# Two-layer transformer with gated feed-forward blocks and three attention head kinds

A Trainium2 kernel in Tile, and a series of changes to it. Each change is traced through the code, then its result is given.

The kernel first records its operations: `Kern` calls `Recorder.add`, which derives each op's dependencies from the boxes logged on every tile, and generators advanced by `tick` interleave norms, gates and bias work with the matmuls. `mm3` makes a float32 product from three TensorE matmuls on float32r high and low parts, mostly made by a ScalarE copy and a Vector subtraction. `ffn` runs its hidden tiles in halves of 12 and 10: `gate_up` writes the `hh` and `hl` tiles, and `product` reads them for the down projection. `schedule` then list-schedules the record on modelled engines, handing out 75 `slots`, 6 `big`, 8 `psum` and 24 `small` places. `issue` emits the ops in that order, with one single-buffer tag per place, and the tile framework adds the semaphores.

## The inputs

The reference program's inputs, by name, type and shape:

~~~text
x: float32 [1, 512, 1024]
positions: int32 [1, 512]
ffn1_norm: float32 [2, 1024]
ffn1_w_gate: float32 [2, 1024, 2816]
ffn1_w_up: float32 [2, 1024, 2816]
ffn1_w_down: float32 [2, 2816, 1024]
mix_norm: float32 [2, 1024]
w_in: float32 [2, 1024, 2208]
mla_q_norm: float32 [2, 384]
mla_w_uq: float32 [2, 384, 768]
mla_kv_norm: float32 [2, 256]
mla_w_ukv: float32 [2, 256, 1024]
diff_lambda_q1: float32 [2, 32]
diff_lambda_k1: float32 [2, 32]
diff_lambda_q2: float32 [2, 32]
diff_lambda_k2: float32 [2, 32]
diff_head_norm: float32 [2, 64]
w_out: float32 [2, 1024, 1024]
ffn2_norm: float32 [2, 1024]
ffn2_w_gate: float32 [2, 1024, 2816]
ffn2_w_up: float32 [2, 1024, 2816]
ffn2_w_down: float32 [2, 2816, 1024]
final_norm: float32 [1024]
~~~

## The kernel

This version passes the check below. Parts that the changes do not touch are left out, as marked.

~~~python
import heapq
import math
from contextlib import ExitStack
from functools import partial
import numpy as np
import concourse.bass as bass
import concourse.tile as tile
from concourse import mybir
F32 = mybir.dt.float32
F32R = mybir.dt.float32r
I32 = mybir.dt.int32
AF = mybir.ActivationFunctionType
ALU = mybir.AluOpType
AX = mybir.AxisListType
P = 128
D = 1024
S = 512
DEPTH = 2
DFF = 2816
KD = D // P
QC = S // P
NJ = DFF // P
NH = (12, 10)
HD = KD // 2
HS = S // 2
EPS = 1e-6
CUT = 288
A_SLOPE = [2.0 ** -(2 * i + 1) for i in range(4)]
C_SLOPE = [2.0 ** -(2 * i + 2) for i in range(4)]
BIG = 3.0e38
G_F1, G_MIX, G_F2, G_FIN, G_Q, G_KV, G_DH = 0, 16, 32, 48, 56, 62, 66
NG = 68
C_ID, C_BONES, C_ONES, C_INV, C_SGN, C_CSC, C_ASC = 0, 128, 256, 384, 385, 386, 388
NCONST = 390
class Base:
    def __init__(self, pool, shape, dtype, name, n):
        self.pool, self.shape, self.dtype, self.name, self.n = pool, list(shape), dtype, name, n
        self.log = []
        self.users = 0
        self.tile = self.place = None
class View:
    def __init__(self, base, box, shape, cuts, plain=True):
        self.base, self.box, self.shape, self.cuts, self.plain = base, box, shape, cuts, plain
    def __getitem__(self, idx):
        if not isinstance(idx, tuple):
            idx = (idx,)
        box, shape = list(self.box), []
        dim = 0
        for d, n in enumerate(self.shape):
            i = idx[d] if d < len(idx) else slice(None)
            if isinstance(i, int):
                lo, hi = i, i + 1
            else:
                lo, hi, _ = i.indices(n)
                shape.append(len(range(*i.indices(n))))
            if self.plain:
                a = self.dims[d] if hasattr(self, "dims") else d
                box[a] = (box[a][0] + lo, box[a][0] + hi)
        v = View(self.base, box, shape, self.cuts + [lambda t: t[idx]], self.plain)
        if self.plain:
            dims = self.dims if hasattr(self, "dims") else list(range(len(self.shape)))
            v.dims = [a for d, a in enumerate(dims) if not (d < len(idx) and isinstance(idx[d], int))]
            if any(isinstance(i, slice) and i.step not in (None, 1) for i in idx):
                v.plain = False
        return v
    def _same(self, cut, shape=None, plain=None):
        v = View(self.base, self.box, self.shape if shape is None else shape, self.cuts + [cut],
                 self.plain if plain is None else plain)
        if hasattr(self, "dims"):
            v.dims = self.dims
        return v
    def bitcast(self, dt):
        return self._same(lambda t: t.bitcast(dt))
    def rearrange(self, pattern, shape, **kw):
        return self._same(lambda t: t.rearrange(pattern, **kw), shape, False)
    def broadcast_to(self, shape):
        return self._same(lambda t: t.broadcast_to(shape), shape, False)
    def real(self):
        t = self.base.tile
        for c in self.cuts:
            t = c(t)
        return t
    def free(self):
        n = 1
        for s in self.shape[1:]:
            n *= s
        return n
class Rows:
    def __init__(self, n, tiles):
        self.n, self.tiles = n, tiles
    def __getitem__(self, idx):
        return self.tiles[idx[1] // self.n][(idx[0], idx[1] % self.n) + tuple(idx[2:])]
class Op:
    __slots__ = ("idx", "eng", "fn", "args", "kw", "dur", "lat", "reads", "writes", "deps", "waits", "outs",
                 "start", "end", "func", "prio", "bases", "hold", "who")
def overlap(a, b):
    return all(x[0] < y[1] and y[0] < x[1] for x, y in zip(a, b))
class Engine:
    def __init__(self, rec, name, nc_eng):
        self.rec, self.name, self.nc_eng = rec, name, nc_eng
    def __getattr__(self, what):
        fn = getattr(self.nc_eng, what)
        def record(*args, after=(), **kw):
            return self.rec.add(self.name, what, fn, args, kw, after)
        return record
SETS = {AF.Silu: 1, AF.Exp: 2, AF.Ln: 2, AF.Sin: 3}
HOP = {("PE", "ACT"): 140, ("PE", "DVE"): 140, ("ACT", "DVE"): 70, ("DVE", "ACT"): 70, ("ACT", "PE"): 205, ("DVE", "PE"): 200,
       ("POOL", "PE"): 90, ("ACT", "POOL"): 155, ("DVE", "POOL"): 145, ("POOL", "ACT"): 15, ("POOL", "DVE"): 15}
class Recorder:
    def __init__(self, nc, pools, sizes, window):
        self.nc = nc
        self.pools, self.sizes, self.window = pools, sizes, window
        self.ops = []
        self.n = 0
        self.hold = {}
        self.tensor = Engine(self, "PE", nc.tensor)
        self.vector = Engine(self, "DVE", nc.vector)
        self.scalar = Engine(self, "ACT", nc.scalar)
        self.gpsimd = Engine(self, "POOL", nc.gpsimd)
        self.sync = Engine(self, "DMA", nc.sync)
    def tile(self, pool, shape, dtype, name):
        self.n += 1
        b = Base(pool, shape, dtype, f"{name}_{self.n}", self.n)
        return View(b, [(0, s) for s in shape], list(shape), [])
    def cost(self, eng, what, args, kw, out):
        n = out.free() if isinstance(out, View) else 1
        psum = any(isinstance(a, View) and a.base.pool == "psum" for a in args[1:])
        if eng == "PE":
            if what == "transpose":
                return 107, 60
            return max(111, (n / 2.4) * (4 if args[1].base.dtype == F32 else 1) + 13), 60
        if eng == "DVE":
            if what in ("tensor_copy", "tensor_scalar") and not psum:
                return 62 + 0.53 * n, 60
            if what in ("tensor_reduce", "tensor_tensor_reduce"):
                n = max(n, args[1].free())
            return 65 + 1.155 * n + (64 if any(isinstance(a, View) and a.free() == 1 for a in args[1:]) else 0), 60
        if eng == "ACT":
            if what == "preload_act_table_set":
                return 1283, 0
            t = (55 if psum else 95) + 0.918 * n
            return t + (180 if "accum_out" in kw else 93 if isinstance(kw.get("scale"), View) else 0), 60
        if eng == "POOL":
            if what == "dma_start":
                return 900, 6500
            return (120 + 1.08 * n if what == "tensor_scalar" else 145 + 2.11 * n), 60
        return max(650, out.shape[0] * 4 * n / 360), 4500
    def add(self, eng, what, fn, args, kw, after):
        o = Op()
        o.idx, o.eng, o.fn, o.args, o.kw = len(self.ops), eng, fn, args, kw
        o.prio, o.hold = o.idx, self.hold
        views = [a for a in list(args) + list(kw.values()) if isinstance(a, View)]
        out = args[0] if args and isinstance(args[0], View) else None
        o.writes = [v for v in (out, kw.get("accum_out")) if v is not None]
        if eng == "DMA" and out is None:
            out = next(iter(views))
        o.reads = [v for v in views if not any(v is w for w in o.writes)] + list(after)
        o.dur, o.lat = self.cost(eng, what, args, kw, out)
        o.func = 2 if what == "preload_act_table_set" else SETS.get(args[2], 0) if what == "activation" else 0
        deps = set()
        for v in o.reads:
            for i, box, w in v.base.log:
                if w and overlap(box, v.box):
                    deps.add(i)
        for v in o.writes:
            for i, box, w in v.base.log:
                if overlap(box, v.box):
                    deps.add(i)
        o.bases = {v.base.n: v.base for v in o.reads + o.writes}
        for b in o.bases.values():
            b.users += 1
        for v in o.reads:
            v.base.log.append((o.idx, v.box, False))
        for v in o.writes:
            inside = lambda box: all(y[0] <= x[0] and x[1] <= y[1] for x, y in zip(box, v.box))
            v.base.log = [e for e in v.base.log if not inside(e[1])] if v.plain else v.base.log
            v.base.log.append((o.idx, v.box, True))
        o.deps = deps
        self.ops.append(o)
        return o
# ... lines 181 to 192 left out
    def schedule(self):
        ops = self.ops
        outs = [[] for _ in ops]
        waits = [0] * len(ops)
        ready = [0.0] * len(ops)
        for o in ops:
            waits[o.idx] = len(o.deps)
            for i in o.deps:
                outs[i].append(o.idx)
        load, first, last = self.spans()
        engines = ["PE", "ACT", "DVE", "POOL", "DMA"]
        free_at = {e: 0.0 for e in engines}
        queue = {e: [] for e in engines}
        left = {}
        room = dict(self.sizes)
        spare = {p: list(range(n)) for p, n in self.sizes.items()}
        events = [0.0]
        releases = []
        done = [False] * len(ops)
        oldest = 0
        table = 0
        order = []
        for o in ops:
            if not waits[o.idx]:
                heapq.heappush(queue[o.eng], (o.prio, o.idx))
        nleft = len(ops)
        t = 0.0
        while nleft:
            while releases and releases[0][0] <= t:
                _, k, pool, n = heapq.heappop(releases)
                room[pool] += 1
                spare[pool].append(n)
                load[pool][oldest:last[k] + 1] -= 1
            moved = True
            while moved:
                moved = False
                for e in engines:
                    if free_at[e] > t:
                        continue
                    q = queue[e]
                    put, pick = [], None
                    while q and len(put) < 96:
                        item = heapq.heappop(q)
                        i = item[1]
                        o = ops[i]
                        ok = ready[i] <= t and i < oldest + self.window[e]
                        if ok:
                            need = {}
                            for k, b in o.bases.items():
                                if k not in left and b.pool in room:
                                    need.setdefault(b.pool, []).append(first[k])
                            for p, fs in need.items():
                                f = max(fs)
                                most = load[p][oldest:f].max() if f > oldest else 0
                                if room[p] < len(fs) + o.hold.get(p, 0) or (f > oldest and most + len(fs) > self.sizes[p]):
                                    ok = False
                        if ok:
                            pick = o
                            break
                        put.append(item)
                    for item in put:
                        heapq.heappush(q, item)
                    if pick is None:
                        continue
                    o = pick
                    moved = True
                    dur = o.dur
                    if o.func:
                        if o.func != table and o.fn.__name__ != "preload_act_table_set":
                            dur += 1283
                        table = o.func
                    o.start, o.end = t, t + dur
                    free_at[e] = o.end
                    heapq.heappush(events, o.end)
                    done[o.idx] = True
                    nleft -= 1
                    order.append(o)
                    end = o.end + o.lat
                    for k, b in o.bases.items():
                        if k not in left:
                            left[k] = [b.users, 0.0]
                            if b.pool in room:
                                room[b.pool] -= 1
                                b.place = spare[b.pool].pop(0)
                                load[b.pool][oldest:first[k]] += 1
                        l = left[k]
                        l[0] -= 1
                        l[1] = max(l[1], end)
                        if not l[0] and b.pool in room:
                            heapq.heappush(releases, (l[1] + 100, k, b.pool, b.place))
                            heapq.heappush(events, l[1] + 100)
                    for i in outs[o.idx]:
                        waits[i] -= 1
                        r = end + HOP.get((o.eng, ops[i].eng), 0)
                        if ops[i].eng == o.eng and o.eng in ("PE", "DMA"):
                            r = o.end if o.eng == "PE" else end
                        ready[i] = max(ready[i], r)
                        if not waits[i]:
                            heapq.heappush(queue[ops[i].eng], (ops[i].prio, i))
                            heapq.heappush(events, ready[i])
# ... lines 293 to 305 left out
    def issue(self):
        for o in self.schedule():
            for b in o.bases.values():
                if b.tile is None:
                    kw = {} if b.place is None else {"tag": f"{b.pool}{b.place}"}
                    b.tile = self.pools[b.pool].tile(b.shape, b.dtype, name=b.name, **kw)
            real = lambda a: a.real() if isinstance(a, View) else a
            o.fn(*[real(a) for a in o.args], **{k: real(a) for k, a in o.kw.items()})
def slowly(steps, n):
    for _ in steps:
        for _ in range(n):
            yield
def finish(steps):
    while True:
        try:
            next(steps)
        except StopIteration as e:
            return e.value
class Kern:
    def __init__(self, ctx, tc, io, out):
        self.nc = tc
        self.io = io
        self.out = out
        self.n = 0
        self.nd, self.ba = [], [[] for _ in range(4)]
        self.running = []
    def name(self, s):
        self.n += 1
        return f"{s}_{self.n}"
    def slot(self, s, dt=F32, parts=P):
        return self.nc.tile("slots", [parts, S], dt, s)
    def pair(self, s):
        return self.slot(s + "h", F32R), self.slot(s + "l", F32R)
    def rows(self, s, shape, dt=F32R):
        n = 1
        for d in shape[2:]:
            n *= d
        n = min(S // n, shape[1])
        return Rows(n, [self.nc.tile("slots", [P, min(n, shape[1] - i)] + list(shape[2:]), dt, s)
                        for i in range(0, shape[1], n)])
    def bigt(self, s, shape, dt=F32):
        return self.nc.tile("big", shape, dt, s)
    def ps(self, s):
        return self.nc.tile("psum", [P, S], F32, s)
    def col(self, s, n=1):
        return self.nc.tile("small", [P, n], F32, s)
    def start(self, steps):
        self.running.append(steps)
    def tick(self):
        for g in list(self.running):
            if next(g, 1):
                self.running.remove(g)
    def ticking(self, steps):
        for _ in steps:
            self.tick()
    def settle(self):
        while self.running:
            self.tick()
    def stream(self, blocks):
        self.pieces = []
        self.loads = []
        for n, b in enumerate(blocks):
            at = len(self.pieces)
            if isinstance(b, tuple):
                bs = [[w[:, i // 2, HD * (i % 2):HD * (i % 2) + HD] for i in range(4)] for w in b]
                self.pieces += [(kind, b) for kind in "abcd" for b in bs]
                self.loads += [at + i for i in (0, 1, 4, 5, 2, 3, 6, 7)]
            else:
                self.pieces.append(("slow" if n in self.slow else "", b))
                self.loads.append(at)
        self.raw = {}
        self.halves = {}
        self.nload = self.nsplit = self.nget = 0
# ... lines 379 to 400 left out
    def split_piece(self, n):
# ... lines 402 to 409 left out
        hi, lo = (Rows(t.n, [self.nc.tile("slots", a.shape, F32R, s) for a in t.tiles]) for s in ("wh", "wl"))
# ... lines 411 to 414 left out
    def advance(self, ahead=1):
# ... lines 416 to 423 left out
        while self.nsplit < len(self.pieces) and self.nsplit < self.nget + 1 + (T["split"] if fold else ahead):
# ... lines 425 to 430 left out
            self.nsplit += 1
    def weight(self, ahead=1):
        self.advance(ahead)
        w = self.halves.pop(self.nget)
        self.raw.pop(self.nget - 6, None)
        self.nget += 1
        return w
    def mm3(self, ps, a, b, first, last, **kw):
        mm = partial(self.nc.tensor.matmul, **kw)
        mm(ps, a[0], b[0], start=first, stop=False)
        mm(ps, a[0], b[1], start=False, stop=False)
        mm(ps, a[1], b[0], start=False, stop=last)
    class Norm:
        pass
    def norm_chunk(self, nm, src, gain, last):
        nc = self.nc
        lo = None
        if gain is not None and nm.fold:
            self.start(self.norm_fold(nm, src, gain, nm.n))
            nm.n += 1
        elif gain is not None:
            lo = self.norm_split(nm, src, gain)
        sq = self.slot("sq")
        nc.scalar.activation(sq, src, AF.Square)
        yield
        if lo:
            lo()
        if nm.acc is None:
            nm.acc = sq
        else:
            nc.gpsimd.tensor_tensor(nm.acc, nm.acc, sq, ALU.add)
        if last:
            yield
            if nm.table:
                nc.scalar.preload_act_table_set("natural_log_exp_and_others", after=[nm.acc])
            nm.r = yield from self.rstd_steps(nm.acc, self.ones, nm.dim)
    def norm_split(self, nm, src, gain):
        nc = self.nc
        hi, lo = self.pair("xg")
        nc.scalar.activation(hi, src, AF.Copy, scale=gain)
        nm.xg.append((hi, lo))
        return lambda: nc.vector.scalar_tensor_tensor(lo, src, gain, hi.bitcast(F32), ALU.mult, ALU.subtract)
    def norm_fold(self, nm, src, gain, m):
        nc = self.nc
        left, right = slice(0, HS), slice(HS, S)
        g = self.slot("xg")
        nm.xg[m] = g
# ... lines 478 to 519 left out
        fac["T3"], fac["T4"] = (h[:, left], l[:, left]), (h[:, right], l[:, right])
    def new_norm(self, dim=D, table=False, fold=False):
        nm = Kern.Norm()
        nm.fold, nm.fac, nm.t, nm.plain, nm.n = fold, {}, {}, None, 0
        nm.xg, nm.acc, nm.r, nm.rc, nm.dim, nm.table = {} if fold else [], None, None, None, dim, table
        return nm
    def rstd_steps(self, acc, ones, dim, parts=P):
        nc = self.nc
        hi, lo = self.pair("ss")
# ... lines 529 to 545 left out
        return r
    def split_steps(self, src, s, scale=None, eng=None, into=None):
        hi, lo = into or (self.pair(s))
        nc = self.nc
# ... lines 550 to 571 left out
    def setup(self, blocks):
        nc, io = self.nc, self.io
        warm = self.slot("warm")
        nc.vector.memset(warm, 0.0)
        ps = self.ps("warm")
        for n in (S, S, P):
            nc.tensor.matmul(ps[:, 0:n], warm[:, 0:P], warm[:, 0:n], start=True, stop=True)
        self.gains = nc.tile("keep", [P, NG], F32, "gains")
        nm = self.new_norm(table=True, fold=True)
        self.stream(blocks)
        src = self.pieces[0][1]
        t, hi, lo = self.rows("wr", src.shape, F32), self.rows("wh", src.shape), self.rows("wl", src.shape)
        def part(i, c):
            a, h, l = (v.tiles[i][:, c] for v in (t, hi, lo))
            nc.sync.dma_start(a, src[:, HD * i + c.start:HD * i + c.stop])
            nc.scalar.copy(h, a)
            nc.vector.tensor_tensor(l, a, h.bitcast(F32), ALU.subtract)
        part(0, slice(0, 2))
        x = [self.slot("x") for _ in range(KD)]
        nm.plain = []
        for k in range(KD):
            nc.sync.dma_start(x[k], io["xT"][:, k, :])
            if k == 0:
                nc.sync.dma_start(self.gains, io["gains"])
            g = self.gains_cols(G_F1, k)
            xh, xl = self.pair("xg")
            nc.scalar.activation(xh, x[k], AF.Copy, scale=g)
            nc.vector.scalar_tensor_tensor(xl, x[k], g, xh.bitcast(F32), ALU.mult, ALU.subtract)
            nm.plain.append((xh, xl))
            if k == 0:
                part(0, slice(2, HD))
                part(1, slice(0, HD))
        self.raw[0], self.halves[0] = t, (hi, lo)
        cst = nc.tile("keep", [P, NCONST], F32, "cst")
        nc.sync.dma_start(cst, io["consts"])
        self.ident = cst[:, C_ID:C_ID + P]
        self.cst = cst
        rep = nc.tile("keep", [P, 256], F32R, "rep")
        nc.vector.tensor_copy(rep, cst[:, C_BONES:C_BONES + 256])
        self.bones = rep[:, 0:P]
        self.ones = rep[:, P:2 * P]
        for k in range(KD):
            self.start(self.norm_chunk(nm, x[k], None, k == KD - 1))
        def fold():
            for k in (0, 4, 1, 5, 2, 6, 3, 7):
                yield from self.norm_fold(nm, x[k], self.gains_cols(G_F1, k), k)
                yield
        self.start(fold())
        return nm
    def setup_angles(self):
        nc, io = self.nc, self.io
        cst = self.cst
        self.posr = nc.tile("keep", [P, S], I32, "posr")
        nc.sync.dma_start(self.posr, io["pos"].partition_broadcast(P))
        self.posc = nc.tile("keep", [P, QC], I32, "posc")
# ... lines 627 to 641 left out
        self.sinT = nc.tile("keep", [P, S], F32, "sinT")
        self.cosT = nc.tile("keep", [P, S], F32, "cosT")
# ... lines 644 to 646 left out
        nc.vector.tensor_tensor(kk, kk, kk, ALU.mult)
        nc.vector.tensor_scalar(self.cosT, kk, -2.0, 1.0, ALU.mult, ALU.add)
    def setup_bias(self, q):
        nc = self.nc
        d, f, nd = self.slot("di", I32), self.slot("df"), self.slot("nd")
        nc.gpsimd.tensor_tensor(d, self.posr, self.posc[:, q:q + 1].broadcast_to([P, S]), ALU.subtract)
        yield
        nc.vector.tensor_copy(f, d)
        nc.vector.scalar_tensor_tensor(nd, f, -1.0, f, ALU.mult, ALU.min)
        yield
        t = nc.tile("dram", [P, S], F32, f"nd{q}")
        nc.sync.dma_start(t, nd)
        self.nd.append(t)
        for h in range(4):
            b = self.slot("bi")
            nc.sync.dma_start(b, self.io["lncm"][h, :, q, :])
            yield
            nc.gpsimd.tensor_tensor(b, b, nd, ALU.add)
            t = nc.tile("dram", [P, S], F32, f"ba{h}_{q}")
            nc.sync.dma_start(t, b)
            self.ba[h].append(t)
    def setup_all(self):
        self.setup_angles()
        for q in range(QC):
            yield
            yield from self.setup_bias(q)
    def ffn_blocks(self, l, f):
        out = []
        for h, n in enumerate(NH):
            at = sum(NH[:h])
            for j in range(at, at + n, 2):
                w = [self.io["wgu"][l, f, j + i] for i in range(2)]
                out += [v[:, i] for v in w for i in range(2)] if (l, f, j) == (0, 0, 0) else [tuple(w)]
            for m in range(KD):
                out += [self.io["wdn"][l, f, m, :, k:min(k + 4, at + n)] for k in range(at, at + n, 4)]
        return out
    def product(self, ps, w, rhs, ks, first, last, i0=0):
        for k in ks:
            self.mm3(ps, (w[0][:, k - i0, :], w[1][:, k - i0, :]), rhs[k], k == first, k == last)
            if k % 2:
                self.tick()
    def folded(self, ps, ws, i, nm, fac, new):
        for n, w in enumerate(ws):
            for k in range(HD):
                while fac not in nm.fac.get(k, ()):
                    self.tick()
                self.mm3(ps[:, HS * n:HS * n + HS], (w[0][:, i, k, :], w[1][:, i, k, :]), nm.fac[k][fac],
                         new and n == k == 0, k == HD - 1, skip_group_check=not (new and n == 0))
            self.tick()
    def gate_up(self, nm, hi, lo, tiles, done):
        nc = self.nc
        r1, r7, r2 = (self.ps("gu") for _ in range(3))
        s1, s7, s2, ul, ur, tl = (self.slot(n) for n in ("s1", "s7", "s2", "u", "u", "t1"))
        two = lambda: [self.weight(), self.weight()]
        w = two()
        self.folded(r1, w, 0, nm, "11", True)
        nc.scalar.copy(s1, r1)
        self.folded(r7, w, 1, nm, "T3", True)
        nc.scalar.copy(s7, r7)
        w = two()
        self.folded(r1, w, 0, nm, "T2", False)
        nc.scalar.copy(s2, r1)
        self.folded(r7, w, 1, nm, "T4", False)
        nc.vector.tensor_tensor(ul, r7, s2, ALU.add)
        w = two()
        self.folded(r1, w, 0, nm, "T1", False)
        nc.vector.tensor_tensor(ur, r1, s7, ALU.add)
        self.folded(r2, w, 1, nm, "21", True)
        nc.vector.tensor_tensor(tl, r2, s1, ALU.add)
        w = two()
        self.folded(r1, w, 0, nm, "22", False)
        self.start(self.gate_steps(nm, (tl, r1), (ul, ur), hi, lo, tiles, done))
    def gate_steps(self, nm, t, u, hi, lo, tiles, done):
        nc = self.nc
        by_tile = lambda a: a.rearrange("p (j s) -> p j s", [P, 2, HS], j=2)
        while nm.r is None:
            yield
        tl, r1 = t
        tr = self.slot("t1")
        r = by_tile(nm.r)
        for h, (a, b) in reversed(list(enumerate(((tl, tl), (tr, r1))))):
            nc.vector.tensor_tensor(by_tile(a), by_tile(b), r[:, h:h + 1].broadcast_to([P, 2, HS]), ALU.mult)
        yield
        nc.scalar.activation(tl, tl, AF.Silu)
        nc.scalar.activation(tr, tr, AF.Silu)
        yield
        for h, a in enumerate((tl, tr)):
            nc.vector.scalar_tensor_tensor(a, u[h], -1.0, a, ALU.mult, ALU.mult)
        yield
        half = [slice(0, HS), slice(HS, S)]
        for h, a in enumerate((tl, tr)):
            nc.scalar.copy(hi[:, :, half[h]], by_tile(a))
        yield
        for h, a in enumerate((tl, tr)):
            nc.vector.tensor_tensor(lo[:, :, half[h]], by_tile(a), hi[:, :, half[h]].bitcast(F32), ALU.subtract)
        done.update(tiles)
    def gate_up_plain(self, nm, hi, lo):
        w = [self.weight()]
        pss = [self.ps("gu"), self.ps("gu")]
        self.product(pss[0], w[0], nm.plain, range(KD - 1), 0, KD - 1)
        w.append(self.weight())
        self.product(pss[1], w[1], nm.plain, range(KD - 1), 0, KD - 1)
        for g in range(2):
            self.product(pss[g], w[g], nm.plain, [KD - 1], 0, KD - 1)
        self.start(self.gate_steps_plain(nm, pss, hi, lo))
    def gate_steps_plain(self, nm, pss, hi, lo):
        nc = self.nc
        while nm.r is None:
            yield
        t = self.slot("t1")
        nc.vector.tensor_tensor(t, pss[0], nm.r, ALU.mult)
        yield
        nc.scalar.activation(t, t, AF.Silu)
        yield
        nc.vector.tensor_tensor(t, pss[1], t, ALU.mult)
        yield
        nc.scalar.copy(hi, t)
        yield
        nc.vector.tensor_tensor(lo, t, hi.bitcast(F32), ALU.subtract)
    def down_steps(self, nm, m, ps, x, after):
        nc = self.nc
        t = self.slot("dt")
        nc.vector.scalar_tensor_tensor(t, ps, 0.5, nm.r, ALU.mult, ALU.mult)
        nc.vector.tensor_tensor(x, x, t, ALU.add)
        if after is None:
            nc.sync.dma_start(self.xd[m], x)
            return
        self.x[m] = x
        yield
        yield from after(m)
    def ffn(self, nm, xs, after, task=None, final=None):
        nc = self.nc
        for half, nh in enumerate(NH):
            hh = [self.bigt("hh", [P, 4, S], F32R) for _ in range(3)]
            hl = [self.bigt("hl", [P, 4, S], F32R) for _ in range(3)]
            h = [(hh[k // 4][:, k % 4, :], hl[k // 4][:, k % 4, :]) for k in range(nh)]
            done = {0, 1} if nm.plain and half == 0 else set()
            for j in range(0, nh, 2):
                if j == 4 and task and half == 0:
                    self.start(slowly(task, 6))
                if nm.plain and half == j == 0:
                    self.gate_up_plain(nm, *h[0])
                    self.gate_up_plain(nm, *h[1])
                else:
                    self.gate_up(nm, hh[j // 4][:, j % 4:j % 4 + 2, :], hl[j // 4][:, j % 4:j % 4 + 2, :], (j, j + 1),
                                 done)
            if half == 1:
                nm.xg = nm.fac = nm.t = nm.plain = None
                xs = [self.xd[m] for m in range(KD)]
            x = {}
            def load_x(m):
                if m < KD:
                    x[m] = self.slot("x")
                    nc.sync.dma_start(x[m], xs[m])
            load_x(0)
            load_x(1)
            for m in range(KD):
                load_x(m + 2)
                if final and half == 1 and m == KD - 1:
                    self.x[m] = x[m]
                    final(h)
                    return
                ps = self.ps("dn")
                for c in range(0, nh, 4):
                    w = self.weight()
                    while not done.issuperset(range(c, min(c + 4, nh))):
                        self.tick()
                    self.product(ps, w, h, range(c, min(c + 4, nh)), 0, nh - 1, c)
                self.start(self.down_steps(nm, m, ps, x[m], after if half == 1 else None))
    def scores(self, terms, qc):
        ps = self.ps("sc")
        c = slice(qc * P, (qc + 1) * P)
        for i, (q, k) in enumerate(terms):
            self.nc.tensor.matmul(ps, q[:, c], k, start=i == 0, stop=i == len(terms) - 1)
        return ps
    def stack(self, s, parts):
        t = self.slot(s, F32R)
        n = 0
        for src in parts:
            m = src.shape[0]
            self.nc.sync.dma_start(t[n:n + m].bitcast(F32), src.bitcast(F32))
            n += m
        return t[0:n]
    def biased_max(self, ps, bias, scale):
        p, nm = self.slot("p"), self.col("nm")
        self.nc.vector.tensor_tensor_reduce(p, ps, bias, -scale, BIG, ALU.add, ALU.min, accum_out=nm)
        return p, p, nm, -1.0
    def plain_max(self, ps):
        nm = self.col("nm")
        self.nc.vector.tensor_reduce(nm, ps, AX.X, ALU.max, negate=True)
        return None, ps, nm, 1.0
    def exp(self, e):
        p, src, nm, scale = e
        if p is None:
            p = self.slot("p")
        s = self.col("s")
        self.nc.scalar.activation(p, src, AF.Exp, bias=nm, scale=scale, accum_out=s)
        return p, s
    def new_pt(self):
        return (self.bigt("pth", [P, QC, S], F32R), self.bigt("ptl", [P, QC, S], F32R))
    def turn(self, u, pt):
        nc = self.nc
        ps = self.ps("tr")
        for k in range(QC):
            c = slice(k * P, (k + 1) * P)
            nc.tensor.transpose(ps[:, c], u["p"][:, c], self.ident)
        c = slice(u["qc"] * P, (u["qc"] + 1) * P)
        u["t"] = (pt[0][:, :, c], pt[1][:, :, c], ps.rearrange("p (k c) -> p k c", [P, QC, P], k=QC))
    def turned_hi(self, u):
        hi, lo, src = u["t"]
        self.nc.scalar.copy(hi, src)
    def turned_lo(self, u):
        hi, lo, src = u["t"]
        self.nc.vector.tensor_tensor(lo, src, hi.bitcast(F32), ALU.subtract)
# ... lines 861 to 894 left out
    def project(self, nm, act, cols=P):
        w = self.weight()
        ps = self.ps("pj")
        for k in range(KD):
            self.mm3(ps[0:cols], (w[0][:, k, :], w[1][:, k, :]), nm.xg[k], k == 0, k == KD - 1)
            if k % 2:
                yield
        self.start(self.projected(nm, ps, act, cols))
    def projected(self, nm, ps, act, n):
        while nm.r is None:
            yield
        t = self.slot("pt")
        self.nc.vector.tensor_tensor(t[0:n], ps[0:n], nm.r[0:n], ALU.mult)
        yield
        yield from act(t)
# ... lines 910 to 943 left out
    def mix(self, l, nm, after):
# ... lines 945 to 948 left out
        def stack_c(t, side):
            def act(x):
                hl = yield from self.split_steps(x, "cs", self.cst[:, C_CSC + t:C_CSC + t + 1] if side == "q" else None)
                for i in range(4):
                    hi, lo = (a[32 * i:32 * i + 32] for a in hl)
                    cb[side, 4 * t + i] = self.stack("c" + side, (hi, hi, lo) if side == "q" else (hi, lo, hi))
                    if i % T["grp"] == T["grp"] - 1:
                        for _ in range(T["yst"]):
                            yield
            return act
        def stack_a(t, side):
            def act(x):
                hl = yield from self.split_steps(x, "as", self.cst[:, C_ASC + t:C_ASC + t + 1] if side == "q" else None)
                for i in range(2):
                    hi, lo = (a[64 * i:64 * i + 64] for a in hl)
                    if side == "q":
                        ab["q", 2 * t + i] = self.stack("aq", (hi, lo))
                    else:
                        ab["kh", 2 * t + i] = self.stack("ah", (hi, hi))
                        ab["kl", 2 * t + i] = self.stack("al", (lo, lo))
                    yield
            return act
        nq, nkv = self.new_norm(384), self.new_norm(256)
        def keep_norm(n, base, t, last):
            return lambda x: self.norm_chunk(n, x, g[:, base + t:base + t + 1], last)
        self.start(self.rcol_steps(nm))
# ... lines 975 to 979 left out
        def values(w, n, cols, t):
            ps = self.ps("pv")
            c = slice(t * P, (t + 1) * P)
            for k in range(KD):
                hi, lo = w[k // n]
                self.mm3(ps[:, 0:cols], (nm.xg[k][0][:, c], nm.xg[k][1][:, c]), (hi[:, k % n, :], lo[:, k % n, :]),
                         k == 0, k == KD - 1)
                if k % 3 == 2:
                    yield
            self.start(valued(ps, va if cols > 256 else vc, t))
# ... lines 990 to 1005 left out
        for t in range(QC):
            self.ticking(values(w, 4, 256, t))
        def fill():
            yield from self.project(nm, stack_c(1, "q"))
            yield from self.project(nm, stack_c(1, "k"))
# ... lines 1011 to 1062 left out
        def head_a(h):
            def load(u):
                u["b"] = self.slot("bias")
                nc.sync.dma_start(u["b"], self.ba[h][u["qc"]])
            def front(u):
                terms = [(ab["q", h], ab["kh", h]), (ab["q", h], ab["kl", h])]
                u["e"] = [self.biased_max(self.scores(terms, u["qc"]), u["b"], A_SLOPE[h])]
            return load, front
        def head_c(h):
            pr, odd = divmod(h, 2)
            def load(u):
                u["b"] = self.slot("bias")
                nc.sync.dma_start(u["b"], self.nd[u["qc"]])
            def front(u):
                u["e"] = []
                for c in range(2):
                    terms = [(cb["q", 2 * h + c], cb["k", 2 * h + c])]
                    u["e"].append(self.biased_max(self.scores(terms, u["qc"]), u["b"], C_SLOPE[h]))
            return load, front
# ... lines 1082 to 1138 left out
        def head_b(h):
            pr, odd = divmod(h, 2)
            def front(u):
                q, k = bt["qk", h]
                terms = [(q[i][0:96], k[j][0:96]) for i, j in ((0, 0), (0, 1), (1, 0))]
                u["e"] = [self.plain_max(self.scores(terms, u["qc"]))]
            return None, front
# ... lines 1146 to 1178 left out
        MO, EO, SO, LO = T["offs"]
# ... lines 1180 to 1220 left out
        def load_x(m):
            if m < KD:
                xs[m] = self.slot("x")
                nc.sync.dma_start(xs[m], self.xd[m])
        def add_steps(m, ps):
            nc.vector.tensor_tensor(xs[m], xs[m], ps, ALU.add)
            self.x[m] = xs[m]
            yield
            yield from after(m)
# ... lines 1230 to 1242 left out
    def run(self):
# ... lines 1244 to 1252 left out
        self.xd = [nc.tile("dram", [P, S], F32, f"xd{k}") for k in range(KD)]
        def follow(base, table, fold):
            nxt = self.new_norm(table=table, fold=fold)
            def after(m):
                nc.sync.dma_start(self.xd[m], self.x[m])
                yield from self.norm_chunk(nxt, self.x[m], g(base, m), m == KD - 1)
                self.x[m] = None
            return nxt, after
# ... lines 1261 to 1273 left out
    def finale(self, nm):
# ... lines 1275 to 1300 left out
        def final(h):
# ... lines 1302 to 1304 left out
            for i, hv in enumerate(halves):
# ... lines 1306 to 1320 left out
                nc.vector.scalar_tensor_tensor(nt[:, hv], ssq[:, hv], 1.0 / D, nt[:, hv], ALU.mult, ALU.mult)
                nc.vector.scalar_tensor_tensor(r[:, hv], nt[:, hv], 1.5, y[:, hv], ALU.add, ALU.mult)
            outs = [self.bigt("out", [P, 4, S]) for _ in range(2)]
            for hv in halves:
                for k in range(KD):
                    o, x = outs[k // 4][:, k % 4, hv], self.x[k][:, hv]
                    if k < last:
                        (nc.gpsimd if k in (0, 2) else nc.vector).tensor_tensor(o, x, r[:, hv], ALU.mult)
                    else:
                        nc.vector.scalar_tensor_tensor(o, x, gain[k], r[:, hv], ALU.mult, ALU.mult)
                    if k % 2:
                        nc.sync.dma_start(self.out[:, k - 1:k + 1, hv], outs[k // 4][:, k % 4 - 1:k % 4 + 1, hv])
        self.ffn(nm, self.xd, after, final=final)
    def gains_cols(self, base, k):
        return self.gains[:, base + k:base + k + 1]
T = {'load': 14, 'split': 4, 'plainload': 6, 'offs': (1, 3, 5, 6), 'fill': (3, 3, 3, 2, 2, 2, 1), 'v': 18, 'pairs': (22, 32, 40), 'tl': 1, 'po': 2, 'grp': 2, 'yst': 2, 'pool': (4, 5, 11, 17, 19, 21, 23, 25), 'cstt': 3, 'psc': 0, 'order': (0, 6, 1, 3, 7, 4, 2, 5)}
SIZES = {'slots': 75, 'big': 6, 'psum': 8, 'small': 24}
WINDOW = {'PE': 600, 'ACT': 250, 'DVE': 400, 'POOL': 1200, 'DMA': 250}
def emit(tc, io, out):
    with ExitStack() as ctx, tc.manual_schedule():
        pool = lambda name, bufs, **kw: ctx.enter_context(tc.tile_pool(name=name, bufs=bufs, **kw))
        pools = {"keep": pool("keep", 1)}
        for name in SIZES:
            pools[name] = pool(name, 1, **({"space": bass.MemoryType.PSUM} if name == "psum" else {}))
        pools["dram"] = pool("dram", 1, space=bass.MemoryType.DRAM)
        rec = Recorder(tc.nc, pools, SIZES, WINDOW)
        Kern(None, rec, io, out).run()
        rec.issue()
def host_layout(inp):
# ... lines 1350 to 1355 left out
    a["posc"] = ca(pos.reshape(QC, P).T)
    def gu(w):
        return w.reshape(DEPTH, KD, P, NJ, P).transpose(0, 3, 2, 1, 4)
    a["wgu"] = ca(np.stack([np.stack([gu(f[n + "_w_gate"]), gu(f[n + "_w_up"])], axis=3)
# ... lines 1360 to 1375 left out
    def cols(v):
        return v.reshape(-1, P).T
# ... lines 1378 to 1401 left out
def kernel(**inputs):
# ... lines 1403 to 1406 left out
    for name, a in host_layout(inputs).items():
        arrays[f"in_{name}_dram"] = a
        io[name] = nc.dram_tensor(f"in_{name}_dram", a.shape, mybir.dt.from_np(a.dtype), kind="ExternalInput").ap()
    out = nc.dram_tensor("out_0_dram", (P, KD, S), F32, kind="ExternalOutput").ap()
# ... lines 1411 to 1416 left out
~~~

## The check

Each version is built for the chip and then run in the instruction-level simulator with its race detector on. The run must end, and the outputs must be finite and agree with the reference within bounds. A version can fail by a data race (a PSUM bank conflict among them), a semaphore race, a deadlock, NaN or inf, wrong values, a read of memory that it has not written, or a refusal by the build. The simulator fills memory that was never written with NaN and refuses most reads of bytes that still belong to an earlier tile. Tile gives a tile its slot at its first write; tiles of one tag take their slots in the order in which the code first writes them, while other ready work may be reordered; a deadlock over slots is found when the kernel is built.

## Change 1, to the kernel above

~~~diff
--- before.py
+++ after.py
@@ -91,7 +91,7 @@
     def __getitem__(self, idx):
         return self.tiles[idx[1] // self.n][(idx[0], idx[1] % self.n) + tuple(idx[2:])]
 class Op:
-    __slots__ = ("idx", "eng", "fn", "args", "kw", "dur", "lat", "reads", "writes", "deps", "waits", "outs",
+    __slots__ = ("idx", "eng", "port", "fn", "args", "kw", "dur", "lat", "reads", "writes", "deps", "waits", "outs",
                  "start", "end", "func", "prio", "bases", "hold", "who")
 def overlap(a, b):
     return all(x[0] < y[1] and y[0] < x[1] for x, y in zip(a, b))
@@ -156,6 +156,8 @@
             out = next(iter(views))
         o.reads = [v for v in views if not any(v is w for w in o.writes)] + list(after)
         o.dur, o.lat = self.cost(eng, what, args, kw, out)
+        o.port = what in ("tensor_tensor", "scalar_tensor_tensor") and (eng == "POOL" or eng == "DVE" and sum(
+            isinstance(a, View) and a.base.pool != "psum" and a.free() > 8 for a in args[1:]) > 1)
         o.func = 2 if what == "preload_act_table_set" else SETS.get(args[2], 0) if what == "activation" else 0
         deps = set()
         for v in o.reads:
@@ -211,6 +213,7 @@
         done = [False] * len(ops)
         oldest = 0
         table = 0
+        port = 0.0
         order = []
         for o in ops:
             if not waits[o.idx]:
@@ -235,7 +238,7 @@
                         item = heapq.heappop(q)
                         i = item[1]
                         o = ops[i]
-                        ok = ready[i] <= t and i < oldest + self.window[e]
+                        ok = ready[i] <= t and i < oldest + self.window[e] and not (o.port and port > t)
                         if ok:
                             need = {}
                             for k, b in o.bases.items():
@@ -263,6 +266,8 @@
                         table = o.func
                     o.start, o.end = t, t + dur
                     free_at[e] = o.end
+                    if o.port:
+                        port = o.end
                     heapq.heappush(events, o.end)
                     done[o.idx] = True
                     nleft -= 1
@@ -458,7 +463,7 @@
         if nm.acc is None:
             nm.acc = sq
         else:
-            nc.gpsimd.tensor_tensor(nm.acc, nm.acc, sq, ALU.add)
+            (nc.vector if nm.dim == D else nc.gpsimd).tensor_tensor(nm.acc, nm.acc, sq, ALU.add)
         if last:
             yield
             if nm.table:
@@ -661,7 +666,7 @@
             b = self.slot("bi")
             nc.sync.dma_start(b, self.io["lncm"][h, :, q, :])
             yield
-            nc.gpsimd.tensor_tensor(b, b, nd, ALU.add)
+            nc.vector.tensor_tensor(b, b, nd, ALU.add)
             t = nc.tile("dram", [P, S], F32, f"ba{h}_{q}")
             nc.sync.dma_start(t, b)
             self.ba[h].append(t)
~~~

The change adds a shared-port rule to `schedule()`, which holds a marked Pool or Vector op back while another runs, and moves the `D`-wide `nm.acc` sums and the `ba` bias adds from GpSimd to Vector. Two things are to be checked: whether every op held by `port` is picked at a later event, and whether the reordered first writes give each `slots` place to a new tile only after its earlier tile's last use.

A picked marked op sets `port = o.end`, and `heapq.heappush(events, o.end)` pushes the same number, so at that event `port > t` is false. A held op returns from `put` to its queue and takes no place while it is held, because `room[b.pool] -= 1` runs only after a pick. Vector is tried before Pool, but its window ends 400 ops past `oldest`. Once a Pool op is the oldest left, Vector's eligible ops are finite, and Pool then gets the port. Every held op is picked.

Each `slots` place is its own tag in a pool made with one buffer. `left[k]` starts at `b.users` and falls by one per picked op; only at zero does the place enter `releases`, and from there `spare`. `issue` emits ops as picked, so every user of the old tile is issued before the new tile's first write. The moved adds keep their edges, since `deps` is built from `base.log` and boxes whatever the engine. Their operands are float32 `slots` tiles, which Vector reads and writes.

Verdict: it passes the check.

Result: the version passed the check.

## Change 2, to the kernel above

This one passes the check and is taken as given; some later changes start from it.

~~~diff
--- before.py
+++ after.py
@@ -134,17 +134,17 @@
                 return 62 + 0.53 * n, 60
             if what in ("tensor_reduce", "tensor_tensor_reduce"):
                 n = max(n, args[1].free())
-            return 65 + 1.155 * n + (64 if any(isinstance(a, View) and a.free() == 1 for a in args[1:]) else 0), 60
+            return 65 + 1.05 * n + (64 if any(isinstance(a, View) and a.free() == 1 for a in args[1:]) else 0), 60
         if eng == "ACT":
             if what == "preload_act_table_set":
                 return 1283, 0
-            t = (55 if psum else 95) + 0.918 * n
+            t = (55 if psum else 95) + 0.835 * n
             return t + (180 if "accum_out" in kw else 93 if isinstance(kw.get("scale"), View) else 0), 60
         if eng == "POOL":
             if what == "dma_start":
-                return 900, 6500
+                return 900, 4200
             return (120 + 1.08 * n if what == "tensor_scalar" else 145 + 2.11 * n), 60
-        return max(650, out.shape[0] * 4 * n / 360), 4500
+        return max(650, out.shape[0] * 4 * n / 360), 2600
     def add(self, eng, what, fn, args, kw, after):
         o = Op()
         o.idx, o.eng, o.fn, o.args, o.kw = len(self.ops), eng, fn, args, kw
~~~

## Change 3, on top of change 1

This one passes the check and is taken as given; some later changes start from it.

~~~diff
--- before.py
+++ after.py
@@ -584,17 +584,18 @@
         self.gains = nc.tile("keep", [P, NG], F32, "gains")
         nm = self.new_norm(table=True, fold=True)
         self.stream(blocks)
-        src = self.pieces[0][1]
-        t, hi, lo = self.rows("wr", src.shape, F32), self.rows("wh", src.shape), self.rows("wl", src.shape)
-        def part(i, c):
-            a, h, l = (v.tiles[i][:, c] for v in (t, hi, lo))
-            nc.sync.dma_start(a, src[:, HD * i + c.start:HD * i + c.stop])
+        first = [self.pieces[i][1] for i in range(4)]
+        ws = [[self.rows(n, b.shape, dt) for n, dt in (("wr", F32), ("wh", F32R), ("wl", F32R))] for b in first]
+        def part(w, c):
+            a, h, l = (v.tiles[c // HD][:, c % HD:c % HD + 2] for v in ws[w])
+            nc.sync.dma_start(a, first[w][:, c:c + 2])
             nc.scalar.copy(h, a)
             nc.vector.tensor_tensor(l, a, h.bitcast(F32), ALU.subtract)
-        part(0, slice(0, 2))
         x = [self.slot("x") for _ in range(KD)]
         nm.plain = []
         for k in range(KD):
+            if k % 2 == 0:
+                part(0, k)
             nc.sync.dma_start(x[k], io["xT"][:, k, :])
             if k == 0:
                 nc.sync.dma_start(self.gains, io["gains"])
@@ -603,10 +604,11 @@
             nc.scalar.activation(xh, x[k], AF.Copy, scale=g)
             nc.vector.scalar_tensor_tensor(xl, x[k], g, xh.bitcast(F32), ALU.mult, ALU.subtract)
             nm.plain.append((xh, xl))
-            if k == 0:
-                part(0, slice(2, HD))
-                part(1, slice(0, HD))
-        self.raw[0], self.halves[0] = t, (hi, lo)
+            if k % 2 == 0:
+                for w in range(1, 4):
+                    part(w, k)
+        for i, (t, hi, lo) in enumerate(ws):
+            self.raw[i], self.halves[i] = t, (hi, lo)
         cst = nc.tile("keep", [P, NCONST], F32, "cst")
         nc.sync.dma_start(cst, io["consts"])
         self.ident = cst[:, C_ID:C_ID + P]
~~~

## Change 4, on top of change 2

~~~diff
--- before.py
+++ after.py
@@ -809,8 +809,6 @@
                 ps = self.ps("dn")
                 for c in range(0, nh, 4):
                     w = self.weight()
-                    while not done.issuperset(range(c, min(c + 4, nh))):
-                        self.tick()
                     self.product(ps, w, h, range(c, min(c + 4, nh)), 0, nh - 1, c)
                 self.start(self.down_steps(nm, m, ps, x[m], after if half == 1 else None))
     def scores(self, terms, qc):
@@ -1333,7 +1331,7 @@
         self.ffn(nm, self.xd, after, final=final)
     def gains_cols(self, base, k):
         return self.gains[:, base + k:base + k + 1]
-T = {'load': 14, 'split': 4, 'plainload': 6, 'offs': (1, 3, 5, 6), 'fill': (3, 3, 3, 2, 2, 2, 1), 'v': 18, 'pairs': (22, 32, 40), 'tl': 1, 'po': 2, 'grp': 2, 'yst': 2, 'pool': (4, 5, 11, 17, 19, 21, 23, 25), 'cstt': 3, 'psc': 0, 'order': (0, 6, 1, 3, 7, 4, 2, 5)}
+T = {'load': 12, 'split': 3, 'plainload': 6, 'offs': (1, 3, 5, 6), 'fill': (3, 3, 3, 2, 2, 2, 1), 'v': 18, 'pairs': (22, 32, 40), 'tl': 1, 'po': 2, 'grp': 2, 'yst': 2, 'pool': (4, 5, 11, 17, 19, 21, 23, 25), 'cstt': 3, 'psc': 0, 'order': (0, 6, 1, 3, 7, 4, 2, 5)}
 SIZES = {'slots': 75, 'big': 6, 'psum': 8, 'small': 24}
 WINDOW = {'PE': 600, 'ACT': 250, 'DVE': 400, 'POOL': 1200, 'DMA': 250}
 def emit(tc, io, out):
~~~

The change removes the loop in `ffn` that ticks until `done` covers a chunk before its down product, and sets `load` to 12 and `split` to 3. Two things are to be checked: whether `gate_steps` has recorded its writes of `hi` and `lo` before `product` records the matmuls that read them, in both halves, and whether `advance` has each piece in `self.halves` when `weight` pops it.

The last pair of a half enters `gate_steps` by `self.start` at the end of `gate_up`. It needs five ticks: the multiply by r, Silu, the multiply by `u`, the copy to `hi`, the subtraction into `lo`. `product` ticks at odd k. In the half of 12 the pair is 10 and 11, and k = 1, 3, 5, 7, 9 give five ticks before `rhs[10]`. In the half of 10 the pair is 8 and 9, and only k = 1, 3, 5, 7 come before `rhs[8]`: four ticks, ending at the `hi` copy.

At k = 8 `mm3` reads `b[1]`, a row of `hl[2]`. Rows 8 and 9 are that tile's only ones, so its `log` holds no write and the matmul gets no edge to one. It claims one of the six `big` places, all used by half 0's six tiles, and reads bytes that still belong to an `hh` or `hl` tile of half 0. The `lo` write follows it.

With `split` at 3, `self.nsplit < self.nget + 1 + ...` still covers piece `nget`; the fault is not there.

Verdict: it reads memory that it has not written, or goes out of bounds.

Result: the version read memory that it had not written, or went out of bounds.

~~~text
RuntimeError: Attempt to read data for sbuf tensor hl_537_4044 (id: 800) accessed memory that's potentially conflicting with
  - hh_46_1699 (line 311, 
~~~

## Change 5, on top of change 2

~~~diff
--- before.py
+++ after.py
@@ -809,8 +809,6 @@
                 ps = self.ps("dn")
                 for c in range(0, nh, 4):
                     w = self.weight()
-                    while not done.issuperset(range(c, min(c + 4, nh))):
-                        self.tick()
                     self.product(ps, w, h, range(c, min(c + 4, nh)), 0, nh - 1, c)
                 self.start(self.down_steps(nm, m, ps, x[m], after if half == 1 else None))
     def scores(self, terms, qc):
@@ -1333,7 +1331,7 @@
         self.ffn(nm, self.xd, after, final=final)
     def gains_cols(self, base, k):
         return self.gains[:, base + k:base + k + 1]
-T = {'load': 14, 'split': 4, 'plainload': 6, 'offs': (1, 3, 5, 6), 'fill': (3, 3, 3, 2, 2, 2, 1), 'v': 18, 'pairs': (22, 32, 40), 'tl': 1, 'po': 2, 'grp': 2, 'yst': 2, 'pool': (4, 5, 11, 17, 19, 21, 23, 25), 'cstt': 3, 'psc': 0, 'order': (0, 6, 1, 3, 7, 4, 2, 5)}
+T = {'load': 12, 'split': 5, 'plainload': 6, 'offs': (1, 3, 5, 6), 'fill': (3, 3, 3, 2, 2, 2, 1), 'v': 18, 'pairs': (22, 32, 40), 'tl': 1, 'po': 2, 'grp': 2, 'yst': 2, 'pool': (4, 5, 11, 17, 19, 21, 23, 25), 'cstt': 3, 'psc': 0, 'order': (0, 6, 1, 3, 7, 4, 2, 5)}
 SIZES = {'slots': 75, 'big': 6, 'psum': 8, 'small': 24}
 WINDOW = {'PE': 600, 'ACT': 250, 'DVE': 400, 'POOL': 1200, 'DMA': 250}
 def emit(tc, io, out):
~~~

The change removes the `done` wait ahead of the down products in `ffn`, and sets `load` to 12 and `split` to 5. Two things are to be checked: whether the ticks inside `product` alone record every `gate_steps` write of `hi` and `lo` before the first matmul that reads it, for both values of `NH`, and whether `self.raw` holds all that `split_piece` needs for the pieces split further ahead.

`product` ticks once after each odd k, and each tick advances a running generator by one step. `gate_steps` writes `hi` in its fourth step and `lo` in its fifth, and for the last pair it is started only after `gate_up`'s last `folded`. For `NH` 12 the last pair starts at row 10, after five ticks (k = 1, 3, 5, 7, 9), so both writes are recorded. For `NH` 10 it starts at row 8, after four ticks (k = 1, 3, 5, 7), so `lo` is not.

The second matmul of `mm3` at k = 8 takes `b[1]` from `hl[2]`, which holds rows 8 and 9 and nothing else in this half. No write is in its `log`, so no edge makes the matmul wait for `lo`. It is `hl[2]`'s first op, in a `big` place that half 0 used, and reads that earlier tile's bytes.

Dropping from `self.raw` is not the cause: with `split` 5 a piece is split up to `nget + 5`, its block of eight begins no earlier than `nget - 2`, and `self.raw.pop(self.nget - 6, None)` has dropped only up to `nget - 7`.

Verdict: it reads memory that it has not written, or goes out of bounds.

Result: the version read memory that it had not written, or went out of bounds.

~~~text
RuntimeError: Attempt to read data for sbuf tensor hl_537_4044 (id: 800) accessed memory that's potentially conflicting with
  - hh_46_1717 (line 311, 
~~~

## Change 6, on top of change 3

~~~diff
--- before.py
+++ after.py
@@ -266,8 +266,6 @@
                         table = o.func
                     o.start, o.end = t, t + dur
                     free_at[e] = o.end
-                    if o.port:
-                        port = o.end
                     heapq.heappush(events, o.end)
                     done[o.idx] = True
                     nleft -= 1
@@ -747,15 +745,16 @@
         for h, a in enumerate((tl, tr)):
             nc.vector.tensor_tensor(lo[:, :, half[h]], by_tile(a), hi[:, :, half[h]].bitcast(F32), ALU.subtract)
         done.update(tiles)
-    def gate_up_plain(self, nm, hi, lo):
-        w = [self.weight()]
-        pss = [self.ps("gu"), self.ps("gu")]
-        self.product(pss[0], w[0], nm.plain, range(KD - 1), 0, KD - 1)
-        w.append(self.weight())
-        self.product(pss[1], w[1], nm.plain, range(KD - 1), 0, KD - 1)
-        for g in range(2):
-            self.product(pss[g], w[g], nm.plain, [KD - 1], 0, KD - 1)
-        self.start(self.gate_steps_plain(nm, pss, hi, lo))
+    def gate_up_plain(self, nm, h):
+        ws = [self.weight() for _ in range(4)]
+        pss = [self.ps("gu") for _ in range(4)]
+        for k in range(KD):
+            for ps, w in zip(pss, ws):
+                self.mm3(ps, (w[0][:, k, :], w[1][:, k, :]), nm.plain[k], k == 0, k == KD - 1)
+            self.tick()
+            self.tick()
+        for j in range(2):
+            self.start(self.gate_steps_plain(nm, pss[2 * j:2 * j + 2], *h[j]))
     def gate_steps_plain(self, nm, pss, hi, lo):
         nc = self.nc
         while nm.r is None:
@@ -792,8 +791,7 @@
                 if j == 4 and task and half == 0:
                     self.start(slowly(task, 6))
                 if nm.plain and half == j == 0:
-                    self.gate_up_plain(nm, *h[0])
-                    self.gate_up_plain(nm, *h[1])
+                    self.gate_up_plain(nm, h)
                 else:
                     self.gate_up(nm, hh[j // 4][:, j % 4:j % 4 + 2, :], hl[j // 4][:, j % 4:j % 4 + 2, :], (j, j + 1),
                                  done)
~~~

The change stops `schedule()` from updating `port`, and makes `gate_up_plain` take four weights and accumulate four `gu` tiles together, chunk by chunk. Two things are to be checked: whether the four `gu` banks, held until `nm.r` exists, leave `psum` room for `rstd_steps` and the following `gate_up`, and whether the order of the four weights matches the gate and up pairs that `gate_steps_plain` writes to `h[0]` and `h[1]`.

Each `gu` tile is [128, 512] float32, one 2 KiB bank, and four of eight are held at least until `gate_steps_plain` sees `nm.r`. In `gate_up`, the last reader of `r7` is the add into `ul`, recorded before the first matmul on `r2`, so two of its three tiles are live at once in the record. That makes six, with two banks free for `rstd_steps`, and `schedule` refuses an early claim that would pass `self.sizes[p]`. The Trainium skill's PSUM page limits the clearing of written-bits to the bank the matmul writes, so the four interleaved groups, each started at `k == 0`, do not disturb each other.

`ffn_blocks` lists the first four pieces as `[v[:, i] for v in w for i in range(2)]`: gate and up of tile 0, then of tile 1. `setup` pre-fills all four. `pss[2 * j:2 * j + 2]` therefore holds gate and up of tile j, and `gate_steps_plain` applies Silu to the first, multiplies by the second and writes `h[j]`.

`port` stays 0.0, so `port > t` is never true and no op is held by it.

Verdict: it passes the check.

Result: the version passed the check.

## Change 7, on top of change 3

~~~diff
--- before.py
+++ after.py
@@ -668,7 +668,7 @@
             b = self.slot("bi")
             nc.sync.dma_start(b, self.io["lncm"][h, :, q, :])
             yield
-            nc.vector.tensor_tensor(b, b, nd, ALU.add)
+            nc.gpsimd.tensor_tensor(b, b, nd, ALU.add)
             t = nc.tile("dram", [P, S], F32, f"ba{h}_{q}")
             nc.sync.dma_start(t, b)
             self.ba[h].append(t)
@@ -747,15 +747,16 @@
         for h, a in enumerate((tl, tr)):
             nc.vector.tensor_tensor(lo[:, :, half[h]], by_tile(a), hi[:, :, half[h]].bitcast(F32), ALU.subtract)
         done.update(tiles)
-    def gate_up_plain(self, nm, hi, lo):
-        w = [self.weight()]
-        pss = [self.ps("gu"), self.ps("gu")]
-        self.product(pss[0], w[0], nm.plain, range(KD - 1), 0, KD - 1)
-        w.append(self.weight())
-        self.product(pss[1], w[1], nm.plain, range(KD - 1), 0, KD - 1)
-        for g in range(2):
-            self.product(pss[g], w[g], nm.plain, [KD - 1], 0, KD - 1)
-        self.start(self.gate_steps_plain(nm, pss, hi, lo))
+    def gate_up_plain(self, nm, h):
+        ws = [self.weight() for _ in range(4)]
+        pss = [self.ps("gu") for _ in range(4)]
+        for k in range(KD):
+            for ps, w in zip(pss, ws):
+                self.mm3(ps, (w[0][:, k, :], w[1][:, k, :]), nm.plain[k], k == 0, k == KD - 1)
+            self.tick()
+            self.tick()
+        for j in range(2):
+            self.start(self.gate_steps_plain(nm, pss[2 * j:2 * j + 2], *h[j]))
     def gate_steps_plain(self, nm, pss, hi, lo):
         nc = self.nc
         while nm.r is None:
@@ -792,8 +793,7 @@
                 if j == 4 and task and half == 0:
                     self.start(slowly(task, 6))
                 if nm.plain and half == j == 0:
-                    self.gate_up_plain(nm, *h[0])
-                    self.gate_up_plain(nm, *h[1])
+                    self.gate_up_plain(nm, h)
                 else:
                     self.gate_up(nm, hh[j // 4][:, j % 4:j % 4 + 2, :], hl[j // 4][:, j % 4:j % 4 + 2, :], (j, j + 1),
                                  done)
~~~

The change returns the `ba` bias add to GpSimd under the port rule, and makes `gate_up_plain` accumulate four `gu` tiles together from four weights. Two things are to be checked: whether the four `gu` banks, held until `nm.r` exists, leave `psum` room for the matmuls that produce `nm.r`, and whether `schedule()` still issues every Vector and Pool op that `port` holds back, with its slots available.

The four `gu` tiles fill four of eight `psum` banks until `gate_steps_plain` reads them. Their matmuls read only weights and `nm.plain`. The sum behind `nm.r` starts from `sq` tiles made from `x`, so it waits for no `gu` result. The next `gate_up` adds `r1` and `r7`; `r2` is first written after `ul`, the last reader of `r7`, is recorded. Six banks are in use, and two stay free for the matmuls that make `nm.r`. In the loop, `self.tick()` runs 8 × 2 = 16 times, which advances the norm's generators while the four groups are recorded. Each group has its own bank, and pieces 0 to 3 are gate and up of tile 0, then of tile 1, so `pss[2 * j:2 * j + 2]` is the pair of tile j.

The `ba` add is a Pool `tensor_tensor`, so it is marked. Picking it sets `port` to its end, and the same time is pushed onto `events`, where held ops are tried again. Vector comes first in `engines`, but its window stops 400 ops past `oldest`, so it cannot keep the port from an oldest Pool op for ever. An op takes no place while it is held, since `spare[b.pool].pop(0)` follows the pick. `b` and `nd` are `slots` tiles, within GpSimd's reach.

Verdict: it passes the check.

Result: the version passed the check.

## Change 8, on top of change 2

~~~diff
--- before.py
+++ after.py
@@ -693,7 +693,7 @@
                 self.mm3(ps[:, HS * n:HS * n + HS], (w[0][:, i, k, :], w[1][:, i, k, :]), nm.fac[k][fac],
                          new and n == k == 0, k == HD - 1, skip_group_check=not (new and n == 0))
             self.tick()
-    def gate_up(self, nm, hi, lo, tiles, done):
+    def gate_up(self, nm, hi, lo):
         nc = self.nc
         r1, r7, r2 = (self.ps("gu") for _ in range(3))
         s1, s7, s2, ul, ur, tl = (self.slot(n) for n in ("s1", "s7", "s2", "u", "u", "t1"))
@@ -715,8 +715,8 @@
         nc.vector.tensor_tensor(tl, r2, s1, ALU.add)
         w = two()
         self.folded(r1, w, 0, nm, "22", False)
-        self.start(self.gate_steps(nm, (tl, r1), (ul, ur), hi, lo, tiles, done))
-    def gate_steps(self, nm, t, u, hi, lo, tiles, done):
+        self.start(self.gate_steps(nm, (tl, r1), (ul, ur), hi, lo))
+    def gate_steps(self, nm, t, u, hi, lo):
         nc = self.nc
         by_tile = lambda a: a.rearrange("p (j s) -> p j s", [P, 2, HS], j=2)
         while nm.r is None:
@@ -739,7 +739,6 @@
         yield
         for h, a in enumerate((tl, tr)):
             nc.vector.tensor_tensor(lo[:, :, half[h]], by_tile(a), hi[:, :, half[h]].bitcast(F32), ALU.subtract)
-        done.update(tiles)
     def gate_up_plain(self, nm, hi, lo):
         w = [self.weight()]
         pss = [self.ps("gu"), self.ps("gu")]
@@ -780,7 +779,6 @@
             hh = [self.bigt("hh", [P, 4, S], F32R) for _ in range(3)]
             hl = [self.bigt("hl", [P, 4, S], F32R) for _ in range(3)]
             h = [(hh[k // 4][:, k % 4, :], hl[k // 4][:, k % 4, :]) for k in range(nh)]
-            done = {0, 1} if nm.plain and half == 0 else set()
             for j in range(0, nh, 2):
                 if j == 4 and task and half == 0:
                     self.start(slowly(task, 6))
@@ -788,8 +786,7 @@
                     self.gate_up_plain(nm, *h[0])
                     self.gate_up_plain(nm, *h[1])
                 else:
-                    self.gate_up(nm, hh[j // 4][:, j % 4:j % 4 + 2, :], hl[j // 4][:, j % 4:j % 4 + 2, :], (j, j + 1),
-                                 done)
+                    self.gate_up(nm, hh[j // 4][:, j % 4:j % 4 + 2, :], hl[j // 4][:, j % 4:j % 4 + 2, :])
             if half == 1:
                 nm.xg = nm.fac = nm.t = nm.plain = None
                 xs = [self.xd[m] for m in range(KD)]
@@ -809,8 +806,6 @@
                 ps = self.ps("dn")
                 for c in range(0, nh, 4):
                     w = self.weight()
-                    while not done.issuperset(range(c, min(c + 4, nh))):
-                        self.tick()
                     self.product(ps, w, h, range(c, min(c + 4, nh)), 0, nh - 1, c)
                 self.start(self.down_steps(nm, m, ps, x[m], after if half == 1 else None))
     def scores(self, terms, qc):
@@ -1333,7 +1328,7 @@
         self.ffn(nm, self.xd, after, final=final)
     def gains_cols(self, base, k):
         return self.gains[:, base + k:base + k + 1]
-T = {'load': 14, 'split': 4, 'plainload': 6, 'offs': (1, 3, 5, 6), 'fill': (3, 3, 3, 2, 2, 2, 1), 'v': 18, 'pairs': (22, 32, 40), 'tl': 1, 'po': 2, 'grp': 2, 'yst': 2, 'pool': (4, 5, 11, 17, 19, 21, 23, 25), 'cstt': 3, 'psc': 0, 'order': (0, 6, 1, 3, 7, 4, 2, 5)}
+T = {'load': 10, 'split': 4, 'plainload': 6, 'offs': (1, 3, 5, 6), 'fill': (3, 3, 3, 2, 2, 2, 1), 'v': 18, 'pairs': (22, 32, 40), 'tl': 1, 'po': 2, 'grp': 2, 'yst': 2, 'pool': (4, 5, 11, 17, 19, 21, 23, 25), 'cstt': 3, 'psc': 0, 'order': (0, 6, 1, 3, 7, 4, 2, 5)}
 SIZES = {'slots': 75, 'big': 6, 'psum': 8, 'small': 24}
 WINDOW = {'PE': 600, 'ACT': 250, 'DVE': 400, 'POOL': 1200, 'DMA': 250}
 def emit(tc, io, out):
~~~

The change removes the `done` set, its arguments and the wait before the down products, and sets `load` to 10. Two things are to be checked: whether `gate_steps` has recorded its last `lo` write before `product` records the matmuls on those tiles, in the half of 12 and the half of 10, and whether ten pieces of load-ahead put every raw block in `self.raw` before `split_piece` uses it.

Without the wait, only `product`'s ticks at odd k stand between the last `gate_up` and the matmuls on its tiles. `gate_steps` yields four times once `nm.r` exists, so its `lo` subtraction is recorded in the fifth tick. The half of 12 ticks at k = 1, 3, 5, 7, 9 before it reads row 10: five, enough. The half of 10 ticks at k = 1, 3, 5, 7 before it reads row 8: four, which end with `nc.scalar.copy` into `hi`.

So `mm3` at k = 8 finds `hi` recorded and `lo` not. Its `b[1]` lies in `hl[2]`, whose rows 8 and 9 come only from that pair. With no write in the `log`, the matmul gets no edge to one and becomes the tile's first op. Its `big` place is one of the six that half 0's tiles used, and it reads their bytes.

The loading lines of `advance` are left out, but the fault above does not depend on `load`: it changes neither `product`'s ticks nor the writes of `hl[2]`.

Verdict: it reads memory that it has not written, or goes out of bounds.

Result: the version read memory that it had not written, or went out of bounds.

~~~text
RuntimeError: Attempt to read data for sbuf tensor hl_533_4044 (id: 800) accessed memory that's potentially conflicting with
  - hh_46_1741 (line 311, 
~~~
